# A change to a kernel

A Trainium2 kernel in Tile. Each change is traced through the code before it is run; then its result is given, and at the end why.

## The inputs

From the reference program:

~~~python
D_MODEL = 2048
BATCH = 1
SEQ = 256
DEPTH = 2
GRID_W = 64
CTX_LEN = 256
N_MIXERS = 2
MIXER_S5 = 0
MIXER_POOL = 1
S5_GROUP = 16
S5_GROUPS = D_MODEL // S5_GROUP
S5_STATE = 64
S5_DT_MIN = 0.001
S5_DT_MAX = 0.1
POOL_WINDOWS = (2, 4, 8, 16)
POOL_GROUPS = len(POOL_WINDOWS)
POOL_CH = D_MODEL // POOL_GROUPS
D_FF = ((8 * D_MODEL // 3 + 255) // 256) * 256
N_MOD = 6
RMS_EPS = 1e-6
POS_BASE = 10000.0
N_S5_LAYERS = (DEPTH + 1) // 2
N_POOL_LAYERS = DEPTH // 2
kernel_name = "hybrid_s5_pool_convffn_dit"
_drawn_inputs = setup_inputs
def setup_inputs(seed: int = 0) -> dict:
    key = jax.random.key(seed)
    ks = jax.random.split(key, 24)
    f32 = jnp.float32
    nrm = lambda k, shp: jax.random.normal(k, shp, f32)
    G, P, C = S5_GROUPS, S5_STATE, S5_GROUP
    s5_lam_re = -0.5 + 0.01 * nrm(ks[5], (N_S5_LAYERS, 2, G, P))
    s5_lam_im = math.pi * jnp.arange(P, dtype=f32) + 0.01 * nrm(ks[6], (N_S5_LAYERS, 2, G, P))
    s5_log_step = jax.random.uniform(ks[7], (N_S5_LAYERS, 2, G), f32,
                                     math.log(S5_DT_MIN), math.log(S5_DT_MAX))
    ffn_conv = 0.3 * nrm(ks[18], (DEPTH, 3, 2 * D_FF))
    ffn_conv = ffn_conv.at[:, 1].add(1.0)
    return {
        "x": nrm(ks[0], (BATCH, SEQ, D_MODEL)),
        "c": nrm(ks[1], (BATCH, D_MODEL)),
        "ctx": nrm(ks[2], (BATCH, CTX_LEN, D_MODEL)),
        "c_ctx": nrm(ks[3], (D_MODEL,)),
        "ada_w": 0.5 * D_MODEL ** -0.5 * nrm(ks[4], (DEPTH, D_MODEL, N_MOD * D_MODEL)),
        "ada_b": 0.01 * nrm(ks[8], (DEPTH, N_MOD * D_MODEL)),
        "norm_g": 1.0 + 0.05 * nrm(ks[9], (DEPTH, 4, D_MODEL)),
        "s5_lam_re": s5_lam_re,
        "s5_lam_im": s5_lam_im,
        "s5_log_step": s5_log_step,
        "s5_b_re": (2 * C) ** -0.5 * nrm(ks[10], (N_S5_LAYERS, 2, G, P, C)),
        "s5_b_im": (2 * C) ** -0.5 * nrm(ks[11], (N_S5_LAYERS, 2, G, P, C)),
        "s5_c_re": P ** -0.5 * nrm(ks[12], (N_S5_LAYERS, 2, G, C, P)),
        "s5_c_im": P ** -0.5 * nrm(ks[13], (N_S5_LAYERS, 2, G, C, P)),
        "s5_d": nrm(ks[14], (N_S5_LAYERS, D_MODEL)),
        "s5_glu_w": D_MODEL ** -0.5 * nrm(ks[15], (N_S5_LAYERS, D_MODEL, 2 * D_MODEL)),
        "pool_w": POOL_CH ** -0.5 * nrm(ks[16], (N_POOL_LAYERS, POOL_GROUPS, POOL_CH, POOL_CH)),
        "pool_scale": 1.0 + 0.1 * nrm(ks[17], (N_POOL_LAYERS, D_MODEL)),
        "ffn_up": D_MODEL ** -0.5 * nrm(ks[19], (DEPTH, D_MODEL, 2 * D_FF)),
        "ffn_conv": ffn_conv,
        "ffn_conv_b": 0.01 * nrm(ks[20], (DEPTH, 2 * D_FF)),
        "ffn_down": D_FF ** -0.5 * nrm(ks[21], (DEPTH, D_FF, D_MODEL)),
    }
def setup_inputs(seed=0):
    import zlib
    import numpy as np
    out = dict(_drawn_inputs(seed))
    spreads = {}
    factors = {'ctx': 33.248,
     'c_ctx': 36.995,
     'ada_b': 3.257,
     's5_lam_re': 64.0,
     'ffn_conv_b': 8.0,
     's5_lam_im': 3.144,
     's5_log_step': 4.293,
     's5_b_re': 4.318,
     's5_b_im': 4.399,
     's5_c_re': 4.35,
     's5_c_im': 4.344}
    for name, (base, spread) in spreads.items():
        noise = np.random.default_rng([zlib.crc32(name.encode()), seed]).standard_normal(out[name].shape)
        drawn = base * np.exp(spread * noise) if base else spread * noise
        out[name] = __import__('jax').numpy.asarray(drawn.astype(out[name].dtype))
    for name, factor in factors.items():
        out[name] = (out[name] * factor).astype(out[name].dtype)
    return out
~~~

## The kernel

This version passes the check below. Parts that the changes do not touch are left out, as marked.

~~~python
import concourse.bass as bass
from concourse import mybir
F16 = mybir.dt.float16
F32 = mybir.dt.float32
I32 = mybir.dt.int32
AF = mybir.ActivationFunctionType
OP = mybir.AluOpType
PSUM = bass.MemoryType.PSUM
DRAM = bass.MemoryType.DRAM
P = 128
NT = 16
SEQ = 256
NG = 128
HG = 64
NFF = 44
WS = 128.0
EPS = 1e-6
MAGIC = 12582912.0
C_ID, C_BO, C_ON, C_MK, C_SEL, C_E = 0, 128, 256, 384, 400, 408
C_N = C_E + 1024
Q_AB, Q_NG, Q_CB, Q_PS, Q_D, Q_C = 0, 192, 320, 496, 512, 528
Q_N = Q_C + 32
class Net:
    def __init__(self, tc, A):
        self.tc, self.nc, self.A = tc, tc.nc, A
    def tt(self, out, a, b, op):
        self.nc.vector.tensor_tensor(out=out, in0=a, in1=b, op=op)
    def mul(self, out, a, b):
        self.tt(out, a, b, OP.mult)
    def add(self, out, a, b):
        self.tt(out, a, b, OP.add)
    def sub(self, out, a, b):
        self.tt(out, a, b, OP.subtract)
    def ts(self, out, a, s1, op0, s2=None, op1=None):
        if op1 is None:
            self.nc.vector.tensor_scalar(out, a, s1, None, op0)
        else:
            self.nc.vector.tensor_scalar(out, a, s1, s2, op0, op1)
    def stt(self, out, a, s, b, op0, op1):
        self.nc.vector.scalar_tensor_tensor(out, a, s, b, op0, op1)
    def act(self, out, a, f, scale=1.0, bias=0.0):
        if isinstance(bias, float) and bias == 0.0:
            self.nc.scalar.activation(out, a, f, scale=scale)
        else:
            self.nc.scalar.activation(out, a, f, bias=bias, scale=scale)
    def copy(self, out, a, scale=1.0):
        self.act(out, a, AF.Copy, scale)
    def mm(self, out, l, r, start, stop):
        self.nc.tensor.matmul(out, l, r, start=start, stop=stop)
    def rsqrt(self, y, a, t):
        yi = y.bitcast(I32)
        ti = t.bitcast(I32)
        self.ts(ti, a.bitcast(I32), 1, OP.logical_shift_right)
        self.ts(yi, ti, -1.0, OP.mult, 1597463007.0, OP.add)
        for _ in range(3):
            self.stt(t, y, -0.5, y, OP.mult, OP.mult)
            self.mul(t, t, a)
            self.stt(y, t, 1.5, y, OP.add, OP.mult)
    def exp(self, out, x, t1, t2):
        self.ts(x, x, -87.0, OP.max, 88.0, OP.min)
# ... lines 61 to 64 left out
        yield 1
        self.stt(x, t1, -0.693359375, x, OP.mult, OP.add)
        yield 1
        self.stt(x, t1, 2.12194440e-4, x, OP.mult, OP.add)
        yield 1
        self.ts(out, x, 1.9875691500e-4, OP.mult, 1.3981999507e-3, OP.add)
# ... lines 71 to 79 left out
        yield 1
        self.stt(out, out, 1.0, x, OP.mult, OP.add)
        yield 1
        self.ts(out, out, 1.0, OP.add)
# ... lines 84 to 88 left out
    def sincos(self, sn, cs, x, j, z, u, v):
# ... lines 90 to 93 left out
        for c in (1.5703125, 4.837512969970703125e-4, 7.54978995489188216e-8):
            self.stt(x, j, -c, x, OP.mult, OP.add)
            yield 1
        self.mul(z, x, x)
# ... lines 98 to 119 left out
        yield 1
        self.stt(v, z, -0.5, v, OP.mult, OP.add)
        yield 1
        self.ts(v, v, 1.0, OP.add)
# ... lines 124 to 129 left out
        yield 1
        self.stt(j, x, -2.0, j, OP.mult, OP.add)
        yield 1
        self.ts(z, x, 0.5, OP.mult, -0.25, OP.add)
# ... lines 134 to 137 left out
        yield 1
        self.stt(x, z, -2.0, x, OP.mult, OP.add)
        yield 1
        self.ts(x, x, -2.0, OP.mult, 1.0, OP.add)
        yield 1
        self.ts(z, j, -1.0, OP.mult, 1.0, OP.add)
        yield 1
        self.mul(sn, u, z)
        yield 1
        self.mul(cs, v, z)
        yield 1
        self.mul(v, v, j)
        yield 1
        self.add(sn, sn, v)
        yield 1
        self.mul(u, u, j)
        yield 1
        self.sub(cs, cs, u)
        yield 1
        self.mul(sn, sn, x)
        yield 1
        self.mul(cs, cs, x)
        yield 1
    PART = (
        [(m, c0, 512) for c0 in (0, 512) for m in range(2)]
        + [(m, 1024, 1024) for m in range(2)]
        + [(m, 0, 2048) for m in range(2, 12)]
    )
    def units(self):
        for i, (m, c0, n) in enumerate(self.PART[:9]):
            kn = 2048 // n
            for k in range(0, NT, kn):
                yield i, k, kn
    def feed(self, n=1):
        for _ in range(n):
            if self.todo:
                self.feed1()
    def feed1(self):
        self.finish()
        i, k0, kn = self.todo.pop(0)
        m, c0, n = self.PART[i]
        nq = n // 4
        w = self.st[self.unit % 3]
        self.nc.sync.dma_start(w, self.A["ada"][self.unit])
        w = w.rearrange("p (k n) -> p k n", k=kn)
        self.unit += 1
        if k0 == 0:
            self.gv = self.ps_gv.tile([P, nq], F32, tag="gv", name=f"gv{i}")
        for k in range(kn):
            for q in range(4):
                self.mm(
                    self.gv[32 * q : 32 * q + 32, :],
                    self.cpad[:, k0 + k, :],
                    w[:, k, q * nq : (q + 1) * nq],
                    k0 + k == 0,
                    k0 + k == NT - 1,
                )
        if k0 + kn == NT:
            self.full = i
    def finish(self):
# ... lines 198 to 200 left out
        self.full = None
        m, c0, n = self.PART[i]
        nq = n // 4
        nb = nq // 128
        rows = self.small.tile([P, nq], F32, tag="rows", name=f"rows{i}")
        self.copy(rows, self.gv)
        pc = self.ps_gc(f"gc{i}", nb)
        for b in range(nb):
            self.mm(pc[:, b, :], rows[:, b * 128 : (b + 1) * 128], self.con[:, C_SEL : C_SEL + 8], True, True)
        j0, nj = c0 // 128, n // 128
        ab = self.par[:, Q_AB + m * 16 + j0 : Q_AB + m * 16 + j0 + nj].rearrange("p (q b) -> p q b", q=4)
        pv = self.small.tile([P, 2, 4, nb], F32, tag="pcs", name=f"pcs{i}")
        self.copy(pv, pc.rearrange("p b (r q) -> p r q b", r=2))
        self.nc.gpsimd.tensor_tensor(
            out=self.mod[:, m, :, j0 : j0 + nj].rearrange("p r (q b) -> p r q b", q=4),
            in0=pv,
            in1=ab[:, None].to_broadcast([P, 2, 4, nb]),
            op=OP.add,
        )
    def run(self, dbg=None):
        tc, nc, A = self.tc, self.nc, self.A
        self.unit = 0
        self.full = None
        self.todo = list(self.units())
        with tc.tile_pool(name="const", bufs=1) as cp, tc.manual_schedule():
            self.con = cp.tile([P, C_E], F32, name="con")
            self.par = cp.tile([P, Q_N], F32, name="par")
            self.cpad = cp.tile([P, NT, 32], F32, name="cpad")
            self.mod = cp.tile([P, 12, 2, NT], F32, name="mod")
            self.Z = cp.tile([P, 4096], F32, name="Z")
            self.st = [cp.tile([P, 2048], F32, name=f"st{i}") for i in range(4)]
            self.G = cp.tile([P, 12288], F32, name="G")
            self.X = cp.tile([P, 4096], F32, name="X")
            self.Y = cp.tile([P, 4160], F32, name="Y")
            self.WH = cp.tile([P, 4096], F32, name="WH")
            self.WL = cp.tile([P, 4096], F32, name="WL")
# ... lines 237 to 239 left out
            self.one = cp.tile([P, 1], F32, name="one")
            nc.vector.memset(self.one, 1.0)
            nc.sync.dma_start(self.con, A["con"][:, :C_E])
            nc.sync.dma_start(self.par, A["par"])
            cc = self.par[:, Q_C : Q_C + 32].rearrange("p (k r) -> p k r", r=2)
            sg = cp.tile([P, NT, 2], F32, name="sg")
            self.act(sg, cc, AF.Sigmoid)
            nc.vector.memset(self.cpad, 0.0)
            self.mul(self.cpad[:, :, 0:2], sg, cc)
            self.ident = self.con[:, C_ID : C_ID + 128]
            self.ones = self.con[:, C_ON : C_ON + 128]
            self.s5(dbg)
            if dbg == "s5":
                for h in range(2):
                    nc.sync.dma_start(A["dz"][0][:, 8 * h : 8 * h + 8], self.zh[h])
                    nc.sync.dma_start(A["dz"][1][:, 8 * h : 8 * h + 8], self.zl[h])
                return
            self.main()
    def s5(self, dbg):
        tc, nc, A = self.tc, self.nc, self.A
        con, par = self.con, self.par
        with tc.tile_pool(name="s5c", bufs=1) as cp, tc.tile_pool(name="tb", bufs=2) as tb, tc.tile_pool(
            name="small", bufs=1
        ) as self.small, tc.tile_pool(name="ps_gv", bufs=1, space=PSUM) as self.ps_gv, tc.tile_pool(
            name="s5y", bufs=1, space=PSUM
        ) as pp, tc.tile_pool(name="s5tr", bufs=2, space=PSUM) as ptr, tc.tile_pool(name="dr", bufs=1, space=DRAM) as dr:
            self.ps_gc = lambda nm, nb: pp.tile([P, nb, 8], F32, tag="gc", name=nm)
# ... lines 267 to 269 left out
            Z = [self.Z[:, i * 2048 : (i + 1) * 2048] for i in range(2)]
            U = self.Y.rearrange("p (g k) -> p g k", k=64)
            Bb = self.WH[:, 0:3072].rearrange("p (v x) -> p v x", v=3)
            TA = self.WH[:, 3072:4032].rearrange("p (k v g) -> p k v g", k=5, v=3)
            scr = dr.tile([16, P, 240], F32, name="scr")
            QX = cp.tile([P, 3, 8, HG], F32, name="QX")
            QY = self.st[3][:, 0:1536].rearrange("p (v s g) -> p v s g", v=3, s=8)
            QO = cp.tile([P, 3, 8, HG], F32, name="QO")
            ab = cp.tile([P, 2, NG], F32, name="ab")
            fr = cp.tile([P, 3, NG], F32, name="fr")
            rst = cp.tile([P, 2, 32], F32, name="rst")
            ck = cp.tile([P, 4, HG], F32, name="ck")
            gsc = cp.tile([P, 4, 4], F32, name="gsc")
# ... lines 283 to 288 left out
            esel = e[1][:, 1024:2048].rearrange("p (g x) -> p g x", g=8)
            nc.sync.dma_start(lam, A["lam"])
            nc.sync.dma_start(cx, A["cck"])
            nc.sync.dma_start(xr, A["xck"])
            nc.sync.dma_start(Bb[:, 1:3], A["b"][0])
            nc.gpsimd.dma_start(pos, A["pck"])
            nc.gpsimd.dma_start(esel, A["con"][:, C_E:].rearrange("p (g x) -> p g x", g=8))
            nc.gpsimd.memset(U[:, HG], 0.0)
            def pos_lo(x):
                v = x.rearrange("p g (r j) -> p (g r) j", j=8)
                self.add(v, v, pos[:, 0:256][:, :, None].to_broadcast([P, 256, 8]))
            def pos_hi(x, tab):
                v = x.rearrange("p g (r j) -> p g r j", j=8)
                self.add(v, v, tab.rearrange("p (g x) -> p g x", g=64)[:, :, None, :].to_broadcast([P, 64, 4, 8]))
            def stats(x, v):
                st = ptr.tile([P, 16, 32], F32, tag="tr", name=f"st{v}")
                for h in range(2):
                    sq = e[4 + h].rearrange("p (g k) -> p g k", k=32)
                    self.act(sq, x[:, h * 64 : (h + 1) * 64], AF.Square)
                    for k in range(4):
                        self.mm(st, con[:, C_BO : C_BO + 128], sq[:, k * 16 : (k + 1) * 16], h == 0 and k == 0, h == 1 and k == 3)
                return st
            def stats2(st, v):
                a = self.small.tile([P, 32], F32, name=f"ra{v}")
                t = self.small.tile([P, 32], F32, name=f"rt{v}")
                nc.vector.tensor_reduce(a, st.rearrange("p g k -> p k g"), mybir.AxisListType.X, OP.add)
                self.ts(a, a, EPS, OP.add)
                self.rsqrt(rst[:, v], a, t)
            def rbc(v):
                return rst[:, v][:, None, :].to_broadcast([P, 64, 32])
            def do(*gens):
                gens = list(gens)
                while gens:
                    for g in list(gens):
                        if next(g, 0) == 0:
                            gens.remove(g)
            def all_(*gens):
                for g in gens:
                    yield from g
                    yield 1
# ... lines 329 to 377 left out
            def powers(h, pw):
                t = tb.tile([P, 2, 4, HG], F32, tag="t", name=f"pt{h}")
# ... lines 380 to 396 left out
            def q_b(QB, pw):
                for lo, s in ((0, 7), (64, 0)):
                    nc.gpsimd.memset(QB[lo : lo + 64, 0, s], 0.0)
                    nc.gpsimd.memset(QB[lo : lo + 64, 1:3, s], 1.0)
                self.copy(QB[0:64, :, 0:7], pw[0:64, 1:4, 6::-1])
                self.copy(QB[64:128, :, 1:8], pw[64:128, 1:4, 0:7])
            def q_o(pw):
                self.copy(QO[0:64], pw[0:64, 1:4])
                self.copy(QO[64:128], pw[64:128, 1:4, ::-1])
            def q_a(pw):
                self.copy(TA[:, 0, 0:2], pw[:, 0:2, 7])
                t = self.small.tile([P, 2, HG], F32, name="qat", tag="sc1")
                for k in range(5):
                    if k < 4:
                        re, im = TA[:, k, 0], TA[:, k, 1]
                        self.mul(t[:, 0], re, re)
                        self.mul(t[:, 1], im, im)
                        self.stt(TA[:, k + 1, 1], re, 2.0, im, OP.mult, OP.mult)
                        self.sub(TA[:, k + 1, 0], t[:, 0], t[:, 1])
                    self.ts(TA[:, k, 2], TA[:, k, 1], -1.0, OP.mult)
            def gsc4(q, r, l):
                return q[:, r, :, l : l + 8].rearrange("p s g -> p g s")[:, :, :, None].to_broadcast([P, 8, 8, 16])
            def c_load(h, b):
                t = self.small.tile([P, 2, 8, 16], F32, name=f"cb{h}_{b}", tag="cb", bufs=3)
                nc.gpsimd.dma_start(t, A["c"][h * 8 + b])
                self.cb[h, b] = t
            self.cb = {}
            def b_ops(h, b, QB, Bk, Bt):
# ... lines 425 to 427 left out
                Cz = self.small.tile([P, 4, 2, 2, 32], F32, name=f"Cz{h}_{b}", tag="Cz", bufs=2)
# ... lines 429 to 439 left out
                for r in range(2):
                    ps = ptr.tile([P, 8, 128], F32, tag="tr", name=f"pb{h}_{b}_{r}")
# ... lines 442 to 444 left out
                lg = ptr.tile([P, 2, 512], F32, tag="tr", name=f"lg{h}_{b}")
# ... lines 446 to 457 left out
                L = self.small.tile([P, 15, 16], F32, name=f"L{h}_{b}", tag="L", bufs=2)
                self.copy(L[:, 7:15].rearrange("p s c -> p (s c)"), lg[:, 1, 0:128])
                self.copy(L[:, 0:7].rearrange("p s c -> p (s c)"), lg[:, 0, 0:112])
                dm = self.small.tile([P, 2, 16], F32, name=f"dm{h}_{b}", tag="dm", bufs=2)
# ... lines 462 to 467 left out
            def s_unit(h, b, Bt):
                bt = Bt.rearrange("p (g r x) -> p g r x", g=8, r=2)
                for g in range(0, 8, 4):
                    G = b * 8 + g
                    ps = ptr.tile([P, 4, 2, 128], F32, tag="tr", name=f"pS{h}_{b}_{g}")
# ... lines 473 to 482 left out
            def tree(ga, gb):
                n, st = 16, 2
                ng = gb - ga
                for lev in range(5):
# ... lines 487 to 489 left out
                    A_ = TA[:, lev, 0, ga:gb][:, None, None, :].to_broadcast([P, n, 2, ng])
                    B_ = TA[:, lev, 1:3, ga:gb][:, None].to_broadcast([P, n, 2, ng])
                    t = [tb.tile([P, n, 2, ng], F32, tag="t", name=f"tr{self.nst}_{i}") for i in range(2)]
# ... lines 493 to 500 left out
            def scan(fill, hook):
                A_ = TA[:, 0, 0][:, None, :].to_broadcast([P, 2, HG])
                for k in range(31):
                    H = Sl[:, k]
                    t1 = self.small.tile([P, 2, HG], F32, name=f"sc1_{self.nst}", tag="sc1")
                    t2 = self.small.tile([P, 2, HG], F32, name=f"sc2_{self.nst}", tag="sc2")
# ... lines 507 to 513 left out
            def o_view(b):
                k = b % 3
                return self.G[:, k * 3072 : (k + 1) * 3072].rearrange("p (v g s c) -> p v g s c", v=3, g=8, s=8)
# ... lines 517 to 519 left out
            def c_ops(h, b):
                cb = self.cb.pop((h, b))
                cd = self.small.tile([P, 8, 16], F32, name=f"cd{h}_{b}", tag="cd", bufs=2)
                O = o_view(b)
                l = b * 8
                def k(r):
                    c = cd if r == 0 else cb[:, r - 1]
                    self.mul(O[:, r], c[:, :, None, :].to_broadcast([P, 8, 8, 16]), gsc4(QO, r, l))
# ... lines 528 to 535 left out
            def m_load(h, b):
                d = scr[h * 8 + b : h * 8 + b + 2].rearrange("u (g c) x -> c (u g) x", c=16)
                for s in range(8):
                    nc.scalar.dma_start(Mt[16 * s : 16 * s + 16], d[:, :, (7 - s) * 16 : (7 - s) * 16 + 128])
            def m_turn(h, b):
                ps = ptr.tile([P, 8, 128], F32, tag="tr", name=f"pm{h}_{b}")
                for g in range(8):
                    nc.tensor.transpose(ps[:, g], Mt[:, 8 * (b % 2) + g], self.ident)
                self.copy(Mm[b % 3], ps)
            def hist(b):
                Hs = Hm[b % 2]
                l = b * 8
                self.copy(Hs[0:64, :, 1:3], Sl[0:64, :, :, l : l + 8].rearrange("p k r g -> p g r k"))
                self.copy(Hs[64:128, :, 1:3], Sl[64:128, ::-1, :, l : l + 8].rearrange("p k r g -> p g r k"))
                nc.gpsimd.tensor_tensor(out=Hs[:, :, 0], in0=Hs[:, :, 1], in1=Hs[:, :, 2], op=OP.add)
            def y_unit(b, y):
                O, M, Hs = o_view(b), Mm[b % 3], Hm[b % 2]
                for gg in range(2):
                    g8 = 2 * (b % 4) + gg
                    for kind in (3, 1, 2, 0):
                        for q in range(4):
                            g = gg * 4 + q
                            o = y[32 * q : 32 * q + 32, g8 * 128 : g8 * 128 + 128]
                            if kind == 3:
                                self.mm(o, U[:, b * 8 + g, 32:64], M[:, g], True, False)
                            else:
                                self.mm(o, Hs[:, g, kind], O[:, kind, g].rearrange("p s c -> p (s c)"), False, kind == 0)
            def y_out(J, y):
                q = tb.tile([P, 8, 8, 16], F32, tag="t", name=f"gq{J}")
                z = tb.tile([P, 8, 8, 16], F32, tag="t", name=f"gz{J}")
# ... lines 566 to 574 left out
                ps = ptr.tile([P, 8, 4, 32], F32, tag="tr", name=f"pz{J}")
# ... lines 576 to 582 left out
            def columns(J, es):
                c = slice(4 * J, 4 * J + 4)
                for v in range(2):
                    self.stt(gsc[:, 2 * v], self.mod[:, 1, v, c], 1.0, par[:, Q_NG + 4 * J : Q_NG + 4 * J + 4], OP.add, OP.mult)
                    self.ts(gsc[:, 2 * v + 1], self.mod[:, 0, v, c], 0.0, OP.add)
                pk = ptr.tile([P, 8, 4, 4], F32, tag="tr", name=f"pk{J}")
                for g in range(8):
                    self.mm(pk[:, g], es[:, g], gsc, True, True)
                j = 32 * (J % 2)
                self.copy(ck[:, :, j : j + 32].rearrange("p v (g q) -> p v g q", g=8), pk.rearrange("p g v q -> p v g q"))
            def modulate(b0, b1):
                n = (b1 - b0) * 8
                for v in (0, 1):
                    sl = U[:, b0 * 8 : b1 * 8, 32 * (1 - v) : 32 * (1 - v) + 32]
                    self.mul(sl, sl, ck[:, 2 * v, b0 * 8 : b0 * 8 + n][:, :, None].to_broadcast([P, n, 32]))
                for v in (0, 1):
                    sl = U[:, b0 * 8 : b1 * 8, 32 * (1 - v) : 32 * (1 - v) + 32]
                    self.add(sl, sl, ck[:, 2 * v + 1, b0 * 8 : b0 * 8 + n][:, :, None].to_broadcast([P, n, 32]))
            def scaled(b0, b1):
                s = slice(b0 * 8, b1 * 8)
                self.mul(U[:, s, 32:64], xr[:, s], rst[:, 1][:, None, :].to_broadcast([P, (b1 - b0) * 8, 32]))
                self.mul(U[:, s, 0:32], cx[:, s], rst[:, 0][:, None, :].to_broadcast([P, (b1 - b0) * 8, 32]))
# ... lines 605 to 640 left out
            rx = e[5].rearrange("p (g k) -> p g k", k=32)
            tab = self.st[3][:, 1536:2048]
            nc.sync.dma_start(Bb[:, 1:3], A["b"][1])
            nc.gpsimd.dma_start(rc, A["cck"][:, HG:, :])
            nc.gpsimd.dma_start(rx, A["xck"][:, HG:, :])
            nc.gpsimd.dma_start(tab, A["pck"][:, 256:])
            pw = pview(Z[1])
            def inputs():
                self.mul(U[:, 0:HG, 0:32], rc, rbc(0))
                yield 1
                pos_hi(rx, tab)
                yield 1
                self.mul(rx, rx, rbc(1))
            es2 = tb.tile([P, 8, 128], F32, tag="t", name="es2")
            nc.gpsimd.dma_start(es2, A["con"][:, C_E:].rearrange("p (g x) -> p g x", g=8))
            def hook0(k):
                if k % 3:
                    self.feed(1)
                if k in (27, 30):
                    columns(2 + (k == 30), es2)
                if k == 8:
                    m_turn(0, 0)
                    m_turn(0, 1)
                    m_load(0, 2)
                if k == 28:
                    m_turn(0, 2)
# ... lines 667 to 670 left out
            def readout(h, extra):
# ... lines 672 to 675 left out
                for b in range(8):
                    if b % 4 == 0:
                        y = pp.tile([P, 1024], F32, tag="y", name=f"y{h}_{b}")
# ... lines 679 to 701 left out
            def modulate1(j, lat):
                s, g = slice(32 * j, 32 * j + 32), [P, 32, 32]
                c = lambda v: ck[:, v, s][:, :, None].to_broadcast(g)
                if lat:
                    self.mul(rx[:, s], rx[:, s], c(0))
                    self.add(U[:, s, 32:64], rx[:, s], c(1))
                else:
                    self.mul(U[:, s, 0:32], U[:, s, 0:32], c(2))
                    self.add(U[:, s, 0:32], U[:, s, 0:32], c(3))
            Bk = [e[3], e[2]] * 4
            bm = [e[4], e[0], Z[1], e[5], e[4], Z[1], e[5], e[4]]
            def extra0(b):
                if b == 1:
                    modulate1(0, False)
                if b == 2:
                    modulate1(1, False)
                if b == 5:
                    q_o(pw)
                    q_a(pw)
                    modulate1(0, True)
                if b == 7:
                    b_ops(1, 0, QY, Bk[0], bm[0])
# ... lines 724 to 727 left out
            next(out)
            modulate1(1, True)
            do(out)
            for b in range(1, 8):
# ... lines 732 to 743 left out
            def hook1(k):
                if k % 2:
                    self.feed(1)
                if k == 8:
                    m_turn(1, 0)
                    m_turn(1, 1)
                    m_load(1, 2)
                if k == 28:
                    m_turn(1, 2)
            fill = c_ops(1, 2)
            scan(fill, hook1)
            do(fill)
            do(readout(1, lambda b: None))
            print("units", self.unit)
            self.feed(-self.unit % 16)
            self.finish()
    def main(self):
        tc, nc, A = self.tc, self.nc, self.A
        par, con = self.par, self.con
        with tc.tile_pool(name="m1", bufs=1) as mp, tc.tile_pool(name="tm", bufs=2) as tm, tc.tile_pool(
            name="mps", bufs=6, space=PSUM
        ) as mps, tc.tile_pool(name="mst", bufs=1, space=PSUM) as mst:
            x = self.X.rearrange("p (k t) -> p k t", t=SEQ)
            ym = self.Y[:, 0:4096].rearrange("p (k t) -> p k t", t=SEQ)
            ghi, glo = (self.G[:, i * 5632 : (i + 1) * 5632].bitcast(F16).rearrange("p (k t) -> p k t", t=SEQ) for i in range(2))
            acc = self.G[:, 11264:12288].rearrange("p (v t) -> p v t", v=4)
            ring = [[t[:, i * 1024 : (i + 1) * 1024].bitcast(F16) for t in (self.WH, self.WL)] for i in range(4)]
            gac = mp.tile([P, 2048], F32, name="gac")
            vec = mp.tile([P, 3, NT], F32, name="vec")
            cvs = mp.tile([P, 2, 3, 88], F32, name="cvs")
            pcm = mp.tile([P, 8 * 4 + 8 * 64], F32, name="pcm")
            uh = lambda k: self.zh[k // 8][:, k % 8]
            ul = lambda k: self.zl[k // 8][:, k % 8]
            cvf = cvs.rearrange("p l w t -> p (l w t)")
            nc.gpsimd.dma_start(pcm, A["pcm"])
            nc.gpsimd.dma_start(cvf, A["cv"])
            nc.gpsimd.dma_start(x, A["xcm"])
            self.slot = 0
            def stage():
                self.slot += 1
                return self.st[self.slot % 3]
            def position():
                self.add(
                    x[:, 0:8].rearrange("p i (r c) -> p (i r) c", c=64),
                    x[:, 0:8].rearrange("p i (r c) -> p (i r) c", c=64),
                    pcm[:, 0:32][:, :, None].to_broadcast([P, 32, 64]),
                )
                self.add(
                    x[:, 8:16].rearrange("p i (r c) -> p i r c", c=64),
                    x[:, 8:16].rearrange("p i (r c) -> p i r c", c=64),
                    pcm[:, 32:].rearrange("p (i c) -> p i c", i=8)[:, :, None, :].to_broadcast([P, 8, 4, 64]),
                )
                self.ts(cvf, cvf, 1.0 / WS, OP.mult)
            def gate(l, n, m, s):
                q = Q_NG + (l * 4 + n) * 16
                self.stt(vec[:, 0], self.mod[:, l * 6 + m, 0], s, par[:, q : q + 16], OP.mult, OP.mult)
            def scale(l, n, m):
                q = Q_NG + (l * 4 + n) * 16
                self.stt(vec[:, 1], self.mod[:, l * 6 + m, 0], 1.0, par[:, q : q + 16], OP.add, OP.mult)
            def gemv():
                for i in range(self.unit // 16, 12):
                    for k in range(NT):
                        w = self.st[3]
                        nc.sync.dma_start(w, A["ada"][self.unit])
                        self.unit += 1
                        yield
                        c = self.cpad[:, k, 0:1]
                        if k == 0:
                            self.ts(gac, w, c, OP.mult)
                        else:
                            self.stt(gac, w, c, gac, OP.mult, OP.add)
                        yield
                    ps = mst.tile([P, NT], F32, tag="sm", name=f"gm{i}")
                    for j in range(NT):
                        self.mm(ps[:, j : j + 1], gac[:, j * 128 : j * 128 + 128], self.one, True, True)
                    self.add(self.mod[:, i, 0], ps, par[:, Q_AB + i * 16 : Q_AB + i * 16 + 16])
                    self.have = i
                self.rate = 0.0
                while True:
                    yield
            self.have = self.unit // 16 - 1
            self.credit = 0.0
            self.busy = False
            adv = gemv()
            def need(m):
                while self.have < m:
                    next(adv)
                    self.busy = not self.busy
            def some():
                self.credit += self.rate
                if self.busy or self.credit >= 1.0:
                    if not self.busy:
                        self.credit -= 1.0
                    next(adv)
                    self.busy = not self.busy
            pieces = []
            ready = {}
            self.piece = self.loaded = 0
            def ensure(p):
                while self.loaded <= p and self.loaded < len(pieces):
                    q = self.loaded
                    self.loaded += 1
                    src = pieces[q]
                    n = src.shape[-1]
                    w = stage()
                    nc.sync.dma_start(w[:, :n], src)
                    hi, lo = (t[:, :n] for t in ring[q % 4])
                    self.copy(hi, w[:, :n], WS)
                    self.stt(lo, w[:, :n], WS, hi, OP.mult, OP.subtract)
                    ready[q] = (hi, lo)
            def take():
                self.piece += 1
                return ready.pop(self.piece - 1)
            fins = []
            def step():
                for g in list(fins):
                    if next(g, 0) == 0:
                        fins.remove(g)
            def after():
                some()
                ensure(self.piece + 3)
                step()
            def drain():
                while fins:
                    step()
                ensure(self.piece + 3)
            def prods(ps, hi, lo, vh, vl, first, last):
                self.mm(ps, hi, vh, first, False)
                self.mm(ps, hi, vl, False, False)
                self.mm(ps, lo, vh, False, last)
            def pair(ps, fin):
                for k0 in (0, 8):
                    hi, lo = (t.rearrange("p (k v n) -> p k v n", k=8, v=2) for t in take())
                    for v in range(2):
                        for k in range(8):
                            prods(ps[v], hi[:, k, v], lo[:, k, v], uh(k0 + k), ul(k0 + k), k0 + k == 0, k0 + k == NT - 1)
                    if k0:
                        fins.append(fin)
                    after()
            def sums(i, ps, sq, s):
                self.nq += 1
                q = acc if i == 0 else tm.tile([P, 4, SEQ], F32, tag="q", name=f"q{self.nq}")
                self.act(ym[:, i], ps, AF.Copy, s)
                self.act(q[:, 0], ps, AF.Square, sq)
                if i == 0:
                    x0 = tm.tile([P, SEQ], F32, tag="y", name=f"x0{self.nq}")
                    self.act(x0, x[:, 0], AF.Square)
                if i < NT - 1:
                    self.act(q[:, 3], x[:, i + 1], AF.Square)
                self.act(q[:, 2], ym[:, i], AF.Square)
                yield 1
                self.stt(q[:, 1], ym[:, i], 2.0, x[:, i], OP.mult, OP.mult)
                if i == 0:
                    self.add(acc[:, 3], acc[:, 3], x0)
                elif i < NT - 1:
                    self.add(acc, acc, q)
                else:
                    self.last_q = q
            self.nq = 0
            def rsqrt2(y, a, t):
                self.ts(t.bitcast(I32), a.bitcast(I32), 1, OP.logical_shift_right)
                self.ts(y.bitcast(I32), t.bitcast(I32), -1.0, OP.mult, 1597463007.0, OP.add)
                c = lambda v, i: v[:, i : i + 1]
                for k in (3.0, 12.0, 768.0):
                    for i in range(2):
                        self.ts(c(t, i), c(y, i), c(a, i), OP.mult, c(y, i), OP.mult)
                    for i in range(2):
                        self.stt(c(y, i), c(t, i), -k, c(y, i), OP.add, OP.mult)
            def norms():
                self.nq += 1
                def total(t, n, nm):
                    ps = mst.tile([P, 4, 2], F32, tag="sm", name=f"{nm}{self.nq}")
                    for v in range(n - 1, -1, -1):
                        for hf in range(2):
                            self.mm(ps[:, v, hf : hf + 1], t[:, v, hf * 128 : hf * 128 + 128], self.ones[:, 0:1], True, True)
                    return ps[:, 0:n]
                sm = tm.tile([P, 4, 2], F32, tag="sa", name=f"sa{self.nq}")
                r = tm.tile([P, 2, 2], F32, tag="r", name=f"r{self.nq}")
                w = tm.tile([P, 2, 2], F32, tag="rw", name=f"rw{self.nq}")
                t = tm.tile([P, 2, 2], F32, tag="rt", name=f"rt{self.nq}")
                bc = mst.tile([P, 2, SEQ], F32, tag="bc", name=f"bc{self.nq}")
                dg = tm.tile([P, 2, 2, 128], F32, tag="dg", name=f"dg{self.nq}", bufs=1)
                for g in fins[:-1]:
                    for _ in g:
                        pass
                self.ts(sm, total(acc, 4, "pa"), 0.0, OP.add)
                self.ts(sm[:, 0], sm[:, 0], EPS, OP.add)
                self.ts(sm[:, 3], sm[:, 3], EPS, OP.add)
                drain()
                self.add(sm[:, 0:3], sm[:, 0:3], total(self.last_q, 3, "pq"))
                def spread(v):
                    for hf in range(2):
                        self.ts(dg[:, v, hf], self.ident, w[:, v, hf : hf + 1], OP.mult, -0.25, OP.mult)
                    for hf in range(2):
                        self.mm(bc[:, v, hf * 128 : hf * 128 + 128], self.ones, dg[:, v, hf], True, True)
                c = lambda v, i: v[:, i : i + 1]
                rsqrt2(w[:, 0], sm[:, 0], t[:, 0])
                self.ts(r[:, 0], w[:, 0], -1.0 / 8192.0, OP.mult)
                spread(0)
                for i in range(2):
                    self.ts(c(t[:, 0], i), c(sm[:, 2], i), c(r[:, 0], i), OP.mult, c(sm[:, 1], i), OP.add)
                for i in range(2):
                    self.ts(c(r[:, 1], i), c(t[:, 0], i), c(r[:, 0], i), OP.mult, c(sm[:, 3], i), OP.add)
                rsqrt2(w[:, 1], r[:, 1], t[:, 1])
                spread(1)
                return bc
            def chain(bc, sh):
                parts = [(0, 1), (1, 2)] + [(i, i + 2) for i in range(2, NT, 2)]
                tl = {}
                def op_t(a, b):
                    self.mul(ym[:, a:b], ym[:, a:b], bc[:, 0][:, None, :].to_broadcast([P, b - a, SEQ]))
                def op_x(a, b):
                    self.add(x[:, a:b], x[:, a:b], ym[:, a:b])
                def op_r(a, b):
                    t = tm.tile([P, 2, SEQ], F32, tag="u", name=f"u{self.nq}_{a}", bufs=3)
                    tl[a] = t
                    self.mul(t[:, : b - a], x[:, a:b], bc[:, 1][:, None, :].to_broadcast([P, b - a, SEQ]))
                    for i in range(a, b):
                        self.act(t[:, i - a], t[:, i - a], AF.Identity, vec[:, 1, i : i + 1], sh[:, i : i + 1])
                    self.copy(self.zh[a // 8][:, a % 8 : a % 8 + b - a], t[:, : b - a])
                def op_lo(a, b):
                    s = slice(a % 8, a % 8 + b - a)
                    self.sub(self.zl[a // 8][:, s], tl.pop(a)[:, : b - a], self.zh[a // 8][:, s])
                op_t(*parts[0])
                for s, ab in enumerate(parts):
                    op_x(*ab)
                    if s + 1 < len(parts):
# ... lines 971 to 977 left out
            def glu_fin(i, ps):
                sg = tm.tile([P, SEQ], F32, tag="sg", name=f"sg{i}")
                y = tm.tile([P, SEQ], F32, tag="y", name=f"y{i}")
                self.act(sg, ps[1], AF.Sigmoid, 1.0 / WS)
                self.stt(y, ps[0], 1.0 / WS, sg, OP.mult, OP.mult)
                yield 1
                yield from sums(i, y, 1.0, vec[:, 0, i : i + 1])
            def glu_job(i):
                ps = [mps.tile([P, SEQ], F32, tag="mm", name=f"pg{i}_{v}") for v in range(2)]
                pair(ps, glu_fin(i, ps))
            def up_fin(l, i, pv):
                h = tm.tile([P, 2, SEQ], F32, tag="hc", name=f"hc{l}_{i}")
                sg = tm.tile([P, SEQ], F32, tag="sg", name=f"sf{l}_{i}")
                c = lambda v: v * NFF + i
                cv = lambda k, v: cvs[:, l, k, c(v) : c(v) + 1]
                for v in range(2):
                    self.act(h[:, v], pv[v], AF.Identity, cv(1, v), par[:, Q_CB + l * 88 + c(v) : Q_CB + l * 88 + c(v) + 1])
                for v in range(2):
                    self.stt(h[:, v, 1:SEQ], pv[v][:, 0 : SEQ - 1], cv(0, v), h[:, v, 1:SEQ], OP.mult, OP.add)
                for v in range(2):
                    self.stt(h[:, v, 0 : SEQ - 1], pv[v][:, 1:SEQ], cv(2, v), h[:, v, 0 : SEQ - 1], OP.mult, OP.add)
                yield 1
                self.act(sg, h[:, 1], AF.Sigmoid)
# ... lines 1001 to 1005 left out
            def up_first(l, bc, sh):
# ... lines 1007 to 1009 left out
                pv = [mps.tile([P, SEQ], F32, tag="mm", name=f"pf{l}_{v}") for v in range(4)]
                k = 0
                for done in chain(bc, sh):
                    while k < done:
                        if k % 8 == 0:
                            ws = [[t.rearrange("p (k n) -> p k n", k=8) for t in ready.pop(p0 + k // 4 + i)] for i in range(2)]
                        for i in range(2):
                            hi, lo = ws[i]
                            for v in range(2):
                                w = slice(v * 128, v * 128 + 128)
                                prods(pv[2 * i + v], hi[:, k % 8, w], lo[:, k % 8, w], uh(k), ul(k), k == 0, k == NT - 1)
                        k += 1
                ensure(p0 + 5)
# ... lines 1023 to 1025 left out
            def up_job(l, i):
                ps = [mps.tile([P, SEQ], F32, tag="mm", name=f"pu{l}_{i}_{v}") for v in range(2)]
                pair(ps, up_fin(l, i, ps))
            def down_job(l, j):
                ps = mps.tile([P, SEQ], F32, tag="mm", name=f"pd{l}_{j}")
                for f0 in (0, 16, 32):
# ... lines 1032 to 1035 left out
                    if f0 == 32:
# ... lines 1037 to 1039 left out
                        fins.append(sums(j, ps, 1.0 / WS, vec[:, 0, j : j + 1]))
                        if j == NT - 1:
                            break
                    after()
            def ffn(l, bc, rates):
                self.rate = rates[0]
                up_first(l, bc, self.mod[:, l * 6 + 3, 0])
                for i in range(2, NFF):
                    up_job(l, i)
                self.rate = rates[1]
                for j in range(NT):
                    down_job(l, j)
            def pooling(bc):
# ... lines 1053 to 1056 left out
                nc.scalar.dma_start(band.rearrange("p h g t -> p (h g t)"), A["band"])
                self.mul(vec[:, 2], self.mod[:, 8, 0], par[:, Q_NG + 80 : Q_NG + 96])
                self.mul(vec[:, 2], vec[:, 2], par[:, Q_PS : Q_PS + 16])
                out = chain(bc, self.mod[:, 6, 0])
                done = 0
                def first(g):
                    nonlocal done
                    while done < 4 * g + 4:
                        done = next(out)
                    hi, lo = (t.rearrange("p (k n) -> p k n", k=4) for t in take())
                    vt = vts[g % 3]
                    pv = [mps.tile([P, 512], F32, tag="mm", name=f"pp{g}_{h}") for h in range(2)]
                    for k in range(4):
                        for h in range(2):
                            s = slice(h * 128, h * 128 + 128)
                            a, b = uh(4 * g + k)[:, s], ul(4 * g + k)[:, s]
                            self.mm(pv[h], a, hi[:, k], k == 0, False)
                            self.mm(pv[h], b, hi[:, k], False, False)
                            self.mm(pv[h], a, lo[:, k], False, k == 3)
                    for h in range(2):
                        self.copy(vt[:, h], pv[h], 1.0 / WS)
                def second(g):
                    vt = vts[g % 3]
                    for o in range(4):
                        ps = mps.tile([P, SEQ], F32, tag="mm", name=f"py{g}_{o}")
                        for h in range(2):
                            self.mm(ps, vt[:, h, o * 128 : o * 128 + 128], band[:, h, g], h == 0, h == 1)
                        i = g * 4 + o
                        fins.append(sums(i, ps, par[:, Q_PS + i : Q_PS + i + 1], vec[:, 2, i : i + 1]))
                        if i < NT - 1:
                            step()
                first(0)
                for g in range(1, 4):
                    first(g)
                    second(g - 1)
                ensure(self.piece + 3)
                second(3)
            half = lambda a: [a[:, :2048], a[:, 2048:]]
            def ffn_pieces(l):
                u = A["up"]
                a, b = half(u[l, 0]), half(u[l, 1])
                pieces.extend([a[0], b[0], a[1], b[1]])
                for i in range(2, NFF):
                    pieces.extend(half(u[l, i]))
                for j in range(NT):
                    d = A["down"][l, j]
                    pieces.extend([d[:, 0:2048], d[:, 2048:4096], d[:, 4096:5632]])
            for i in range(NT):
                pieces.extend(half(A["glu"][i]))
            ffn_pieces(0)
            pieces.extend(A["pool"][g] for g in range(4))
            ffn_pieces(1)
            ensure(3)
            need(2)
            position()
            gate(0, 1, 2, 1.0)
            self.rate = 0.8
            for i in range(NT):
                glu_job(i)
            need(4)
            scale(0, 2, 4)
            bc = norms()
            ffn(0, bc, (0.58, 0.8))
            need(7)
            scale(1, 0, 1)
            bc = norms()
            pooling(bc)
            need(10)
            scale(1, 2, 4)
            bc = norms()
            ffn(1, bc, (0.25, 0.25))
            bc = norms()
            for i in range(0, NT, 2):
                self.mul(ym[:, i : i + 2], ym[:, i : i + 2], bc[:, 0][:, None, :].to_broadcast([P, 2, SEQ]))
                self.add(x[:, i : i + 2], x[:, i : i + 2], ym[:, i : i + 2])
                nc.sync.dma_start(A["out"][:, i : i + 2], x[:, i : i + 2])
def prep(inputs):
    import numpy as np
    f = {k: np.asarray(v) for k, v in inputs.items()}
    D = {}
    col = lambda a: np.moveaxis(a.reshape(a.shape[:-1] + (-1, 128)), -1, 0)
    gam = np.arange(128).reshape(4, 4, 8).transpose(0, 2, 1).reshape(128)
    def ck(a):
        return a.reshape(32, 8, 128, 16)[:, :, gam].transpose(1, 3, 2, 0).reshape(128, 128, 32)
    x = f["x"][0]
    D["xck"] = ck(x)
    D["cck"] = ck(f["ctx"][0])
    D["xcm"] = x.reshape(256, 16, 128).transpose(2, 1, 0)
    quarter = 512
    om = (1.0 / (np.float32(10000.0) ** (np.arange(quarter, dtype=np.float32) / np.float32(quarter)))).astype(np.float32)
    def enc(n):
        a = np.arange(n, dtype=np.float32)[:, None] * om[None]
        return np.concatenate([np.sin(a), np.cos(a)], -1).astype(np.float32)
    er, ec = enc(4), enc(64)
    r_ck = np.broadcast_to(er.T.reshape(64, 16, 4)[gam[:64]].transpose(1, 0, 2)[None], (8, 16, 64, 4)).reshape(128, 256)
# ... lines 1152 to 1174 left out
    D["con"] = con
    par = [
        col(f["ada_b"].reshape(12, 2048)).reshape(128, 192),
        col(f["norm_g"].reshape(8, 2048)).reshape(128, 128),
# ... lines 1179 to 1182 left out
    ]
    D["par"] = np.concatenate(par, 1)
    D["cv"] = col(f["ffn_conv"].reshape(6, 11264)).reshape(128, 528)
    dp = lambda a: a[:, gam].transpose(0, 2, 1).reshape(128, 128)
# ... lines 1187 to 1196 left out
    D["cz"] = cz.reshape(16, 128, 4, 2, 2, 32)
    ada = []
    for m, c0, n in Net.PART:
        w = f["ada_w"][m // 6][:, (m % 6) * 2048 + c0 : (m % 6) * 2048 + c0 + n]
        kn = 2048 // n
        ada.append(w.reshape(16 // kn, kn, 128, n).transpose(0, 2, 1, 3).reshape(16 // kn, 128, 2048))
    D["ada"] = np.concatenate(ada)
    D["glu"] = f["s5_glu_w"][0].reshape(16, 128, 2, 16, 128).transpose(3, 1, 0, 2, 4).reshape(16, 128, 4096)
    D["up"] = f["ffn_up"].reshape(2, 16, 128, 2, 44, 128).transpose(0, 4, 2, 1, 3, 5).reshape(2, 44, 128, 4096)
# ... lines 1206 to 1208 left out
def kernel(**inputs):
# ... lines 1210 to 1212 left out
    from concourse.bass_utils import run_bass_kernel_spmd
    nc = bacc.Bacc("TRN2", target_bir_lowering=False, num_devices=1)
    arrays = prep(inputs)
    A = {k: nc.dram_tensor(k, v.shape, mybir.dt.from_np(v.dtype), kind="ExternalInput").ap() for k, v in arrays.items()}
    A["out"] = nc.dram_tensor("out_0_dram", (128, 16, 256), F32, kind="ExternalOutput").ap()
# ... lines 1218 to 1223 left out
~~~

## The check

Each version is built for the chip and then run in the instruction-level simulator with its race detector on. The run must end, and the outputs must be finite and agree with the reference within bounds. A version can fail by a data race, a semaphore race, a deadlock, NaN or inf, wrong values, a read of memory that it has not written, or a refusal by the build. The simulator fills memory that was never written with NaN and refuses most reads of bytes that still belong to an earlier tile. Tile gives a tile its slot at its first write; tiles of one tag take their slots in the order in which the code first writes them, while other ready work may be reordered; a deadlock over slots is found when the kernel is built.

## Change 1, to the kernel above

~~~diff
--- before.py
+++ after.py
@@ -161,7 +161,8 @@
     PART = (
         [(m, c0, 512) for c0 in (0, 512) for m in range(2)]
         + [(m, 1024, 1024) for m in range(2)]
-        + [(m, 0, 2048) for m in range(2, 12)]
+        + [(m, 0, 2048) for m in range(2, 5)]
+        + [(m, c0, 512) for m in range(5, 12) for c0 in range(0, 2048, 512)]
     )
     def units(self):
         for i, (m, c0, n) in enumerate(self.PART[:9]):
@@ -768,7 +769,8 @@
             ghi, glo = (self.G[:, i * 5632 : (i + 1) * 5632].bitcast(F16).rearrange("p (k t) -> p k t", t=SEQ) for i in range(2))
             acc = self.G[:, 11264:12288].rearrange("p (v t) -> p v t", v=4)
             ring = [[t[:, i * 1024 : (i + 1) * 1024].bitcast(F16) for t in (self.WH, self.WL)] for i in range(4)]
-            gac = mp.tile([P, 2048], F32, name="gac")
+            gac = mp.tile([P, 512], F32, name="gac")
+            ring_a = [self.st[3], mp.tile([P, 2048], F32, name="ra")]
             vec = mp.tile([P, 3, NT], F32, name="vec")
             cvs = mp.tile([P, 2, 3, 88], F32, name="cvs")
             pcm = mp.tile([P, 8 * 4 + 8 * 64], F32, name="pcm")
@@ -801,41 +803,47 @@
                 q = Q_NG + (l * 4 + n) * 16
                 self.stt(vec[:, 1], self.mod[:, l * 6 + m, 0], 1.0, par[:, q : q + 16], OP.add, OP.mult)
             def gemv():
-                for i in range(self.unit // 16, 12):
-                    for k in range(NT):
-                        w = self.st[3]
-                        nc.sync.dma_start(w, A["ada"][self.unit])
-                        self.unit += 1
+                base, i0 = self.unit, self.have * 4 + 4
+                todo = [(m, q, k) for m in range(self.have + 1, 12) for q in range(4) for k in range(0, NT, 4)]
+                def load(u):
+                    if u < len(todo):
+                        nc.sync.dma_start(ring_a[u % 2], A["ada"][base + u])
+                load(0)
+                load(1)
+                yield
+                for u, (m, q, k0) in enumerate(todo):
+                    w = ring_a[u % 2].rearrange("p (k n) -> p k n", k=4)
+                    for k in range(4):
+                        if k == 1 and u:
+                            load(u + 1)
+                        c = self.cpad[:, k0 + k, 0:1]
+                        if k0 + k == 0:
+                            self.ts(gac, w[:, k], c, OP.mult)
+                        else:
+                            self.stt(gac, w[:, k], c, gac, OP.mult, OP.add)
                         yield
-                        c = self.cpad[:, k, 0:1]
-                        if k == 0:
-                            self.ts(gac, w, c, OP.mult)
-                        else:
-                            self.stt(gac, w, c, gac, OP.mult, OP.add)
-                        yield
-                    ps = mst.tile([P, NT], F32, tag="sm", name=f"gm{i}")
-                    for j in range(NT):
-                        self.mm(ps[:, j : j + 1], gac[:, j * 128 : j * 128 + 128], self.one, True, True)
-                    self.add(self.mod[:, i, 0], ps, par[:, Q_AB + i * 16 : Q_AB + i * 16 + 16])
-                    self.have = i
+                    if k0 == 12:
+                        ps = mst.tile([P, 4], F32, tag="sm", name=f"gm{m}_{q}")
+                        for j in range(4):
+                            self.mm(ps[:, j : j + 1], gac[:, j * 128 : j * 128 + 128], self.one, True, True)
+                        c = slice(4 * q, 4 * q + 4)
+                        self.add(self.mod[:, m, 0, c], ps, par[:, Q_AB + m * 16 + 4 * q : Q_AB + m * 16 + 4 * q + 4])
+                        if q == 3:
+                            self.have = m
                 self.rate = 0.0
                 while True:
                     yield
             self.have = self.unit // 16 - 1
             self.credit = 0.0
-            self.busy = False
             adv = gemv()
             def need(m):
                 while self.have < m:
                     next(adv)
-                    self.busy = not self.busy
             def some():
                 self.credit += self.rate
-                if self.busy or self.credit >= 1.0:
-                    if not self.busy:
-                        self.credit -= 1.0
+                while self.credit >= 1.0:
+                    self.credit -= 1.0
                     next(adv)
-                    self.busy = not self.busy
             pieces = []
             ready = {}
             self.piece = self.loaded = 0
@@ -1110,13 +1118,13 @@
             need(2)
             position()
             gate(0, 1, 2, 1.0)
-            self.rate = 0.8
+            self.rate = 3.2
             for i in range(NT):
                 glu_job(i)
             need(4)
             scale(0, 2, 4)
             bc = norms()
-            ffn(0, bc, (0.58, 0.8))
+            ffn(0, bc, (2.3, 3.2))
             need(7)
             scale(1, 0, 1)
             bc = norms()
@@ -1124,7 +1132,7 @@
             need(10)
             scale(1, 2, 4)
             bc = norms()
-            ffn(1, bc, (0.25, 0.25))
+            ffn(1, bc, (1.0,1.0))
             bc = norms()
             for i in range(0, NT, 2):
                 self.mul(ym[:, i : i + 2], ym[:, i : i + 2], bc[:, 0][:, None, :].to_broadcast([P, 2, SEQ]))
~~~

### Trace

1. Hunks in the diff's order.
 - `PART`: m = 2..4 stay whole 2048-column entries; m = 5..11 become four 512-column entries each. Touches `units`, `feed1`, `finish` and the layout of `D["ada"]`.
 - `main` tiles: `gac` shrinks from [P, 2048] to [P, 512]; `ring_a` is `self.st[3]` plus a new [P, 2048] tile "ra" in pool m1.
 - `gemv`: a two-buffer load of 4-chunk pieces, with a [P, 4] PSUM tile per quarter under tag "sm".
 - `need`, `some`: `self.busy` goes; several advances are possible per call.
 - Rates become 3.2, then (2.3, 3.2), then (1.0, 1.0).

2. Does `units` still address the same entries? `self.PART[:9]` takes four 512 entries, two 1024 entries and the three entries m = 2, 3, 4. Units: 4·4 + 2·8 + 3·16 = 80. These are the same nine tuples as before, so `feed1` and `finish` see unchanged data and shapes.

3. Does the DRAM table have the pieces that are read? In `prep`, 512 columns give kn = 4 and a reshape to (4, 4, 128, 512), transposed to (4, 128, 4, 512): four pieces per entry. Total 80 + 28·4 = 192 rows, the count of the old table. If `self.unit` is 80, `base = 80` and `todo` holds 7·4·4 = 112 triples. Row 80 + u is entry (m, q), piece k/4, in the order `m`, `q`, `k`. The last row is 80 + 111 = 191, in bounds.

4. Is `self.unit` really 80 on entry? If s5 ended at 64, m = 4 would be read from 2048-column rows as 512-column pieces and come out wrong. The printed feeds are 20 in `hook0` (31 steps less 11 multiples of 3), 15 in `hook1`, and `self.feed(-self.unit % 16)`. Other feeds may sit in left-out lines of `readout` and others, so the count cannot be completed from print. The old rates give a cross-check on the printed calls. glu calls `after` 32 times, at 0.8 giving 25.6; up's printed jobs call it 84 times, at 0.58 giving 48.7; down calls it 47 times, at 0.8 giving 37.6. The sum is 111.9, against 7·16 = 112 units for m = 5..11. That fits 80 and a saturated `todo`. No printed line contradicts it, but it remains an inference.

5. Ring by hand. The first `next` runs `load(0)` into st[3] and `load(1)` into ra, then yields. Trip u = 0: `w = ring_a[0]`, k = 0..3, and no load because `u` is 0. Trip u = 1: k = 0 reads ra; at k = 1 `load(2)` writes st[3], after all four reads of u = 0 were traced. Middle trip u = 50: `load(51)` writes ra, whose readers at u = 49 are already traced. Last trip u = 111: `load(112)` fails `u < len(todo)`. Each slot is thus written once before each use, and every overwrite is traced after its readers. Tile makes the DMA wait for those VectorE reads.

6. Who else owns st[3]? In `main`, `stage` returns `self.st[self.slot % 3]`, so only 0..2. In s5 it served as `QY` and `tab`, whole tiles of the same object, so the first load is ordered behind their readers. The new tile ra is written by `load(1)` before u = 1 reads it, and its address may reuse space of released s5 pools, which Tile orders by release.

7. Can the sync queue deadlock? `load(u + 1)` waits on VectorE work of u − 1; the stage DMAs behind it wait on that too. The VectorE work waits only on loads u − 1 and earlier instructions. Every wait points backwards in traced order, so there is no cycle.

8. Arithmetic. `w[:, k]` is [P, 512], and `self.cpad[:, k0 + k, 0:1]` is an fp32 per-partition scalar. The piece's row is (k0 + k)·128 + p, matching `cpad`'s chunk k0 + k. `if k0 + k == 0` restarts `gac` once per quarter, since k0 runs 0, 4, 8, 12 inside each q. At `k0 == 12`, four matmuls turn `gac[:, j*128 : ...]` into column j, for j = 0..3, with slices up to 512, inside the new tile. The target `self.mod[:, m, 0, 4q..4q+4]` and the bias `Q_AB + m * 16 + 4 * q` are the same sixteen columns in quarters.

9. Is overwriting `gac` early possible? The next quarter's `ts` on `gac` comes after the matmuls that read it; that write-after-read crosses engines and Tile tracks it. Reuse of the local `c` as a slice is harmless, since it is reassigned at the next k.

10. PSUM. mps takes 6 banks, mst takes "sm" and "bc": 8. The new gm tile pads to the same one bank. The four matmuls each use start True on disjoint columns. By the Trainium skill's PSUM page a `first_mm` clears bits, not data, and nothing accumulates later, so the columns survive. The `add` has one PSUM input. Could `norms` hold "sm" while `gemv` wants it? `total` results are consumed by `ts` or `add` directly, and `drain` runs only `step` and `ensure`, not `some`.

11. SBUF grows by 8192 − 6144 = 2048 bytes. Printed const tiles: 1632 + 2240 + 2048 + 1536 + 16384 + 32768 + 49152 + 16384 + 16640 + 16384 + 16384 + 32 + 128 = 171712. m1: 2048 + 8192 + 192 + 2112 + 2176 = 14720. tm: q 8192, y 2048, four small tags 256, dg 2048, u 6144, sg 2048, hc 4096, together 24832. The sum is 211264 against about 212,800 (about 208 KiB), leaving about 1,500 bytes. `self.zh` and `self.zl` (16384 bytes) come from left-out lines; as separate tiles they would have overflowed the old version, so they must lie in an existing tile. A further hidden tile above about 1,500 bytes would break this; none is printed.

12. Is `mod` ready where read without a `need`? Advances: m = j takes 64, plus the first load and one to run the tail. By the end of glu there are 102 advances, and m = 5 is set at the 66th. `pooling` reads m = 8: needed 258; available by then about 446 on the printed calls. m = 10 needs 386, and `need(10)` covers it. m = 11 needs 450, so on those calls about four more `after` calls in `ffn(1)`. The old pace: 111.92 credits, with the closing advance needing 113, so five calls at 0.25. The new pace is not later. The line that forms the gate for m = 11 is left out; it tolerated the older timing.

13. After the end, `self.rate = 0.0` may be overwritten by `rates[1]`, but `while True: yield` absorbs further `next` calls. `while self.credit >= 1.0` subtracts before each, so it terminates. `self.have = m` at q = 3 ends every `need` loop.

14. Weighing. No certain fault emerged. Two residual risks remain: the unit count of 80 (step 4) and the margin of about 1,500 bytes (step 11). The riskiest new access is the reload of a ring slot, closed by `if k == 1 and u: load(u + 1)`, which comes only after the slot's four reads. The forecast is that the version passes.

Verdict before the run: it passes the check (chance of passing: 83 in 100).

### Result

The version passed the check.

## Why change 1 passed

A near version deadlocked:

~~~text
DeadlockException: Deadlock detected!
Tile pa16_6243 (needed by I-6244, InstMatmult from kernel.py::49) is waiting for a slot of tag 'sm' of pool 'mst' (bufs=1); all of that tag's slots are held by gm6_5847.
If the tiles on a line above must be live at the same time, raise bufs= for their tag or give some of them another tag.
  line 1226, in kernel: with tile.TileContext(nc) as tc:
~~~

From that version to this one:

~~~diff
--- before.py
+++ after.py
@@ -824,10 +824,10 @@
                         yield
                     if k0 == 12:
-                        if q == 0:
-                            ps = mst.tile([P, NT], F32, tag="sm", name=f"gm{m}")
+                        ps = mst.tile([P, 4], F32, tag="sm", name=f"gm{m}_{q}")
                         for j in range(4):
-                            self.mm(ps[:, 4 * q + j : 4 * q + j + 1], gac[:, j * 128 : j * 128 + 128], self.one, True, True)
+                            self.mm(ps[:, j : j + 1], gac[:, j * 128 : j * 128 + 128], self.one, True, True)
+                        c = slice(4 * q, 4 * q + 4)
+                        self.add(self.mod[:, m, 0, c], ps, par[:, Q_AB + m * 16 + 4 * q : Q_AB + m * 16 + 4 * q + 4])
                         if q == 3:
-                            self.add(self.mod[:, m, 0], ps, par[:, Q_AB + m * 16 : Q_AB + m * 16 + 16])
                             self.have = m
                 self.rate = 0.0
~~~

The place most likely to break is the single slot of tag `"sm"` in pool `mst`, which `gemv` shares with `norms`. This version writes and finishes a PSUM tile inside one advance. `ps = mst.tile([P, 4], ...)`, its four matmuls and `self.add(self.mod[:, m, 0, c], ps, ...)` stand with no `yield` between them, so no `gm` tile is still open when `need` or `some` returns.

The near version opened `ps` at `q == 0` and added it only at `q == 3`, with 48 yields between. At rate 3.2 the 32 `after` calls of the glu phase give 102 advances. Entry 6 takes its tile at the 82nd and would add at the 130th. `need(4)` advances nothing, because `self.have` is already 5. `norms` then asks for `pa16` while `gm6` still has accesses to come, which are traced only after `norms`. With `bufs=1`, and each engine held to the written order by `tc.manual_schedule()`, neither can go first; the message names both: `pa16_6243` waits and the slot is "held by gm6_5847".

The rule, a tag's slot being held until its tile's last access, comes from Tile and the message. The ring is safe because `load(u + 1)` at `k == 1` follows the slot's last four reads in code order.

On a chip. No chip run of this version is shown, and a pass in the simulator leaves that open.

The trace in hindsight. Right forecast, but the decisive risk was closed only partly. Step 10 asked whether `norms` holds "sm" "while `gemv` wants it"; the near fault is the reverse, a `gm` tile open when `norms` wants the slot. Its facts about `total` and `drain` are true, yet the closing fact, no `yield` between tile and `add`, is missing. Step 7 weighed only the sync queue for deadlock.

Step 6 is false in "whole tiles of the same object": `QY` and `tab` are slices of `self.st[3]`, columns 0:1536 and 1536:2048.

Steps 4 and 12 misread the old pace. The old `some` made at most one advance per call, and a unit took two advances. The 163 printed `after` calls could therefore finish at most 81 units, not 111.9, so the match with 112 in step 4 is no evidence for 80. On the printed calls the old version reached m = 11 about 32 calls into `ffn(1)`, not five; that the new pace is not later still holds. The counts for this version hold: 80 units, 192 rows, 211264 bytes, 102 advances. Steps 4, 11 and 12 rested on left-out lines; the pass settles the space doubt and, as far as the output shows, the unit count and the timing of `mod`.

To carry over. When a generator's work is split into smaller advances, check that every tile from a one-slot tag shared with other code is taken and last used between the same two yields. Count the advances up to each other user of that tag.
